# A change to a kernel

A Trainium2 kernel in Tile. Each change is traced through the code before it is run; then its result is given, and at the end why.

## The inputs

From the reference program:

~~~python
D_MODEL = 1024
BATCH = 1
SEQ = 256
DEPTH = 2
N_A_LAYERS = DEPTH // 2
N_B_LAYERS = DEPTH - N_A_LAYERS
HEAD_DIM = 64
N_HEADS_A = D_MODEL // HEAD_DIM
WIDTH_A = N_HEADS_A * HEAD_DIM
DECAY_LORA = 64
ICLR_LORA = 64
N_HEADS_B = D_MODEL // HEAD_DIM
WIDTH_B = N_HEADS_B * HEAD_DIM
MOBA_BLOCK = 256
MOBA_TOPK = 3
QUERY_CHUNK = 16
ROPE_THETA = 500000.0
ROPE_DIM = HEAD_DIM // 4
RMS_EPS = 1e-6
GN_EPS = 64e-5
NEG = -1e30
DEPTH_2 = 1
N_META = 16
EPS = 1e-6
BLOCK = 128
D_RNN = D_MODEL
RG_BLOCKS = 8
RG_BS = D_RNN // RG_BLOCKS
CONV_W = 4
RG_C = 8.0
MLA_HEADS = 16
Q_LORA = 384
KV_LORA = 256
QK_NOPE = 64
QK_ROPE = 32
V_DIM = 64
ROPE_BASE = 10000.0
PEER_HEADS = 8
PEER_NKEYS = 128
PEER_EXPERTS = PEER_NKEYS * PEER_NKEYS
PEER_QDIM = 256
PEER_TOPK = 16
IN_SIZES = (D_RNN, D_RNN, Q_LORA, KV_LORA, QK_ROPE, D_MODEL, D_MODEL)
IN_SPLITS = tuple(int(s) for s in np.cumsum(IN_SIZES)[:-1])
D_IN = int(sum(IN_SIZES))
_drawn_inputs = setup_inputs
def setup_inputs(seed=0):
    out = dict(first_inputs(seed))
    for name, value in second_inputs(seed + 1).items():
        if name != "x":
            out[name + "_2"] = value
    return out
def setup_inputs(seed=0):
    import zlib
    import numpy as np
    out = dict(_drawn_inputs(seed))
    spreads = {}
    factors = {'gn_w_a': 3.192,
     'gn_b_a': 3.029,
     'norm_kv': 5.745,
     'k_norm': 6.43,
     'norm_b': 5.958,
     'q_norm_b': 8.0,
     'norm1_g_2': 15.472,
     'rg_ba_2': 64.0,
     'rg_bx_2': 64.0,
     'q_norm_g_2': 34.015,
     'kv_norm_g_2': 41.901,
     'norm2_g_2': 121.979,
     'final_g_2': 183.979,
     'conv_b_2': 8.0}
    for name, (base, spread) in spreads.items():
        noise = np.random.default_rng([zlib.crc32(name.encode()), seed]).standard_normal(out[name].shape)
        drawn = base * np.exp(spread * noise) if base else spread * noise
        out[name] = jnp.asarray(drawn.astype(out[name].dtype))
    for name, factor in factors.items():
        out[name] = (out[name] * factor).astype(out[name].dtype)
    return out
~~~

## The kernel

This version passes the check below. Parts that the changes do not touch are left out, as marked.

~~~python
import math
from contextlib import ExitStack, nullcontext
from itertools import chain, cycle, zip_longest
import numpy as np
import concourse.bass as bass
import concourse.tile as tile
from concourse import mybir
from concourse._compat import with_exitstack
F32 = mybir.dt.float32
F32R = mybir.dt.float32r
F16 = mybir.dt.float16
U32 = mybir.dt.uint32
# ... lines 13 to 17 left out
P = 128
D = 1024
KT = D // P
T = 256
META = 16
TM = T + META
H = 16
HD = 64
CH = 64
NCH = T // CH
GW = 256
B = CH // 2
NU = 8
NB = H * NCH // 2
EXPMH = math.exp(-0.5)
TILES = ((0, P), (P, P))
TILESM = ((META, P), (META + P, P), (0, META))
DEBUG = None
# ... lines 36 to 44 stand in the diff
FB = 99
WU = 10
COLS = ["norm_a", "mu0", "mu1", "mu2", "mu3", "mu4", "mu5", "w0", "a0", "kk", "ka", "rk",
        "norm_kv", "norm_b", "norm1", "cw0", "cw1", "cw2", "cw3", "cb", "rg_ba", "rg_bx",
        "lam", "norm2"]
CIDX = {n: i for i, n in enumerate(COLS)}
def dump(tc, name, ap, dtype=F32):
    if DEBUG is None:
# ... lines 53 to 56 left out
class Ctx:
    pass
def hi_lo(nc, xh, xl, x, engine=None):
    nc.scalar.activation(xh, x, AF.Copy)
    return (engine or nc.vector).tensor_sub(xl, x, xh.bitcast(F32)).ins
def load_group(g, w, cols=GW, kt=KT, after=None):
    nc = g.nc
    wh = g.wsp.tile([P, kt, cols], F32R, tag="wh", name="wh")
    wl = g.wsp.tile([P, kt, cols], F32R, tag="wl", name="wl")
    step = min(kt, D // cols)
    for k in range(0, kt, step):
        ks = slice(k, min(kt, k + step))
        raw = g.wraw.tile([P, step, cols], F32, tag="raw", name="raw")[:, 0:ks.stop - k]
        nc.sync.dma_start(raw, w[:, ks])
# ... lines 71 to 91 stand in the diff
    return mm3(
        g.nc, out,
        lambda k: (xh[:, k, t0:t0 + nt], xl[:, k, t0:t0 + nt]),
        lambda k: (wh[:, k, :], wl[:, k, :]), kt)
def token_sums(nc, out, ones, sq, tiles, first, last):
    for j, (t0, nt) in enumerate(tiles):
        nc.tensor.matmul(out[0:nt, j:j + 1], sq[:, t0:t0 + nt], ones[:, 0:1], start=(first and j == 0), stop=last,
                         skip_group_check=True)
def rms_cols(g, pool, pst, squares, tiles, tag):
    nc = g.nc
    for i, sq in enumerate(squares):
        token_sums(nc, pst, g.ones, sq, tiles, i == 0, i == len(squares) - 1)
    m, y = (pool.tile([P, len(tiles)], F32, tag=tag + u, name=u) for u in ("ms", "rs"))
    whole = sum(nt == P for _, nt in tiles)
# ... lines 106 to 112 left out
def cols_to_rows(g, pool, ps, y, tiles, tag, bank="sm", bufs=2):
    pr = ps.tile([P, 512], F32, tag=bank, name="prow")
    for j, (t0, nt) in enumerate(tiles):
        dg = pool.tile([P, T], F32, tag=tag, name="dg", bufs=bufs)
# ... lines 117 to 120 left out
    V = nc.vector
    nc.scalar.activation(y, m, AF.Abs_reciprocal_sqrt)
    for _ in range(2):
# ... lines 124 to 126 left out
def residual_proj(g, ps, w_dram, zh, zl, xt, off=0, tag="mm"):
    def bank():
        return ps.tile([P, 512], F32, tag=tag, name="por")
# ... lines 130 to 144 left out
        xv = xt[:, 2 * q + f:2 * q + f + n, :]
        g.nc.vector.tensor_add(xv, xv, pv[:, f:f + n])
    g.next.tiles(2 * q)
def z_transposed(g, ps, z, zh, zl, q, tt, tag="sm", scale=1.0):
# ... lines 149 to 156 left out
def layer_a(g, a, xt, pxi, following):
    tc, nc = g.tc, g.nc
    V, S, G, PE = nc.vector, nc.scalar, nc.gpsimd, nc.tensor
    with ExitStack() as ctx:
        px = ctx.enter_context(tc.tile_pool(name="a_x", bufs=1))
# ... lines 162 to 183 left out
        r.psi = ctx.enter_context(tc.tile_pool(name="a_psi", bufs=1, space=PSUM, reuse_waits="tile"))
        r.pp = ctx.enter_context(tc.tile_pool(name="a_pp", bufs=1, space=PSUM, reuse_waits="tile"))
        ps = ctx.enter_context(tc.tile_pool(name="a_mm", bufs=2, space=PSUM, reuse_waits="tile"))
        pk = ctx.enter_context(tc.tile_pool(name="a_k", bufs=1, side="right", reuse_waits="tile"))
        r.pe = c_e.enter_context(tc.tile_pool(name="a_e", bufs=1, side="right"))
        turn = cycle(range(4))
# ... lines 190 to 194 left out
        pf = c_f.enter_context(tc.tile_pool(name="a_front", bufs=1, reuse_waits="tile"))
        hp = pf.tile([P, KT, T + 1], F32, tag="hp", name="hp")
        V.memset(hp[:, :, 0:1], 0.0)
        xx = pf.tile([P, KT, T], F32, tag="xx", name="xx")
        warm = ps.tile([P, 512], F32, tag="mm", name="warm")
        def warm_up(n, by):
            for _ in range(n):
                PE.matmul(warm[:, 0:P], g.ones, by, start=True, stop=True)
        warm_up(12, g.ones)
        for k in range(0, KT, 2):
            S.activation(xx[:, k:k + 2, :], xt[:, k:k + 2, :], AF.Square)
            if 0 < k < KT - 2:
                V.tensor_add(xx[:, k:k + 2, :], xx[:, k:k + 2, :], xx[:, k - 2:k, :])
        V.tensor_add(xx[:, KT - 4, :], xx[:, KT - 4, :], xx[:, KT - 3, :])
# ... lines 209 to 216 stand in the diff
        rb = cols_to_rows(g, pf, ps, rs, TILES, "xi", "mm", 4)[:, 0:T]
        warm_up(WU, xx[:, KT - 1, 0:P])
        seen = set()
        def normed(k):
            if k not in seen:
# ... lines 222 to 250 stand in the diff
            S.activation(dst[:, 2 * q:2 * q + 2, :], p.rearrange("p (f t) -> p f t", f=2), AF.Copy)
        def first_two(dst, x):
# ... lines 253 to 275 stand in the diff
                                    lambda k: [t[:, k, :] for t in x])
            S.activation(r.kr[:, 1, 2 * q:2 * q + 2, :], p.rearrange("p (f t) -> p f t", f=2), AF.Copy)
        def tok(name, q, x, put):
            w = load_group(g, a[name][q])
            p = ps.tile([P, 512], F32, tag="mm", name="pt")
            for tt in range(2):
                yield from in_parts(p[:, tt * GW:(tt + 1) * GW], lambda k: [t[:, k, tt * P:(tt + 1) * P] for t in x],
                                    lambda k: [t[:, k, :] for t in w])
            put(q, p)
        def value(q, p):
            S.activation(r.gt[:, q].rearrange("p t c -> p (t c)"), p, AF.Copy)
        def spread(q):
            for par in range(2):
                r0 = par * 64
                S.activation(r.vu[r0:r0 + 64, 4 * q:4 * q + 4, par::2, :].rearrange("p h c d -> p c h d"),
                             r.gt[r0:r0 + 64, q].rearrange("p t (h d) -> p t h d", h=4), AF.Copy)
        def gate(q, p):
            pv = p.rearrange("p (t c) -> p t c", t=2)
# ... lines 294 to 316 stand in the diff
        def place(q):
            return pxi.tile([P, 4, NCH, 2, CH], F32, tag=("xih", "xil")[q % 2], name="am")
        ams = [place(0), place(1)]
        def scores(q):
            gr[q] = Ctx()
            gr[q].am = ams.pop(0) if ams else place(q)
            yield from products(g, r, q, kb[q], gr[q].am, nb)
        def keys(q):
            kb[q] = yield from prep(g, r, q)
        def main():
            yield from keys(0)
            for q in range(4):
                for _ in zip_longest(scores(q), keys(q + 1) if q < 3 else ()):
                    yield
        kb = {}
        run([query(0, x)])
        def values():
            for q in range(4):
# ... lines 335 to 346 stand in the diff
        pv = ctx.enter_context(tc.tile_pool(name="a_v", bufs=1, side="right", reuse_waits="tile"))
        r.vu = pv.tile([P, H, NCH, HD], F32, name="vu")
        r.rr = pv.tile([P, NB, 2, B], F32, name="rr")
# ... lines 350 to 356 stand in the diff
        for q in range(4):
            spread(q)
        c_f.close()
        po = ctx.enter_context(tc.tile_pool(name="a_o", bufs=1, reuse_waits="tile"))
        r.p3 = ctx.enter_context(tc.tile_pool(name="a_3", bufs=2, reuse_waits="tile"))
# ... lines 362 to 364 left out
        def steps(q0, c, n):
# ... lines 366 to 376 left out
        def gated():
            for q in range(4):
                yield from tok("wa_g", q, xg, gate)
                with tc.issue_after(r.pow) if r.pow else nullcontext():
# ... lines 381 to 387 stand in the diff
        def outs(q0, tt):
            if not zs:
                zs.append(1)
                r.zh = pxi.tile([P, KT, T], F32R, tag="xih", name="zh")
                r.zl = pxi.tile([P, KT, T], F32R, tag="xil", name="zl")
            with tc.issue_after(r.gated), tc.issue_after(r.chain):
# ... lines 394 to 400 left out
        def out_proj(q, k0):
            g.lo = (V, V) if k0 else (G, V)
            wh, wl = load_group(g, a["wa_o"][q][:, k0:k0 + 4], kt=4)
            if q not in pw:
                pw[q] = r.pp.tile([P, 512], F32, tag=f"p{q}", name="po") if q < 2 else \
                    ps.tile([P, 512], F32, tag="mm", name="po")
            for f in range(2):
                n = 0
                for k in range(4):
                    hi, lo = (t[:, k, f * P:(f + 1) * P] for t in (wh, wl))
# ... lines 411 to 427 left out
        g.lo = G, V
# ... lines 429 to 436 left out
        g.next = following()
# ... lines 438 to 440 left out
        g.lo = V, V
def key_norms(g, r, ps, pool):
    nc = g.nc
    V, S, PE = nc.vector, nc.scalar, nc.tensor
    pn = ps.tile([P, 512], F32, tag="mm", name="pn")
    for k in range(KT):
        sq = pool.tile([P, T], F32, tag=("sg", "aa")[k % 2], name="ksq")
# ... lines 448 to 452 left out
def prep(g, r, q):
    nc, pe = g.nc, r.pe
    V, S, G, PE = nc.vector, nc.scalar, nc.gpsimd, nc.tensor
# ... lines 456 to 462 left out
    sg, aa = et("sg"), et("aa")
# ... lines 464 to 470 left out
        S.activation(dst, dst, AF.Identity, scale=0.5, bias=r.half)
    yield
    sc, sp, spp = et("sc"), et("sp"), et("spp")
# ... lines 474 to 483 left out
    S.activation(gs, gs, AF.Exp, scale=-EXPMH)
    G.tensor_mul(r.gm[:, 2 * q:2 * q + 2], gs[:, :, :, None].to_broadcast([P, 2, NCH - 1, 2]),
                 g.sel2[:, None, None, :].to_broadcast([P, 2, NCH - 1, 2]))
    S.activation(e2, sp, AF.Exp, scale=EXPMH)
    S.activation(e0, spp, AF.Exp, scale=-EXPMH)
    S.activation(e1, sp, AF.Exp, scale=-EXPMH)
# ... lines 490 to 513 left out
    for tt in range(2):
# ... lines 515 to 520 left out
def run(steps, turns=True):
    for _ in zip_longest(*steps) if turns else chain(*steps):
# ... lines 523 to 525 left out
    V, S, PE = nc.vector, nc.scalar, nc.tensor
    for h in range(4):
        f, hp = h // 2, (h % 2) * 64
# ... lines 529 to 549 left out
    V, S = nc.vector, nc.scalar
# ... lines 551 to 557 left out
        parts = []
        for n, cols in enumerate((slice(j + 1, cut), slice(cut, B)) if j < B - HALF else (slice(j + 1, B),)):
            w = cols.stop - cols.start
            t = pf.tile([P, 2 * T], F32, tag="xi", name="t", bufs=4)[:, 0:j * w].rearrange("p (i c) -> p i c", i=j)
            V.tensor_mul(t, nt[:, j, 0:j, None].to_broadcast([P, j, w]), x[:, j:j + 1, cols].to_broadcast([P, j, w]))
            parts.append((t, cols))
        for t, cols in parts:
# ... lines 565 to 576 left out
    S, PE = nc.scalar, nc.tensor
    am = gr[q].am
    y = r.p3.tile([P, NU, B], F32, tag="y", name="y")
    py, px = (r.psi.tile([P, 512], F32, tag=f"i{q % 2}", name="pi")[:, 0:NU * B].rearrange("p (u s) -> p u s", u=NU)
              for _ in range(2))
    at = [(64 - par * 64, h, 2 * cp + par, h * 2 + cp) for h in range(4) for cp in range(2) for par in range(2)]
# ... lines 583 to 595 left out
    nc, p3 = g.nc, r.p3
    V, S, G, PE = nc.vector, nc.scalar, nc.gpsimd, nc.tensor
# ... lines 598 to 603 left out
        return pool.tile([P, 512], F32, tag=tag, name="pl")
# ... lines 605 to 644 left out
    G = g.nc.gpsimd
# ... lines 646 to 651 left out
    for tt in range(2):
# ... lines 653 to 661 left out
    V, S, G = g.nc.vector, g.nc.scalar, g.nc.gpsimd
    def small(tag):
        return r.p3.tile([P, 8], F32, tag=tag, name=tag, bufs=4)
    yv = py.rearrange("p (h d) -> p h d", h=8)
    st, mn, vr, va, rs = (small(u) for u in ("st", "mn", "vr", "va", "rsy"))
# ... lines 667 to 677 left out
    V = g.nc.vector
# ... lines 679 to 682 left out
class Scaled:
    def __init__(self, g, pool, x, col, n, tags):
        self.g, self.x, self.col = g, x, col
        self.pair = tuple(pool.tile([P, KT, n], F32R, tag=t, name=t) for t in tags[0:2])
        self.sq = pool.tile([P, KT, n], F32, tag=tags[2], name="sq") if len(tags) > 2 else None
    def tiles(self, k0):
        g, nc = self.g, self.g.nc
        for k in range(k0, k0 + 2):
            x, (xh, xl) = self.x[:, k, :], (t[:, k, :] for t in self.pair)
            self.last = nc.scalar.activation(xh, x, AF.Copy, scale=g.col(self.col, k)).ins
            nc.vector.scalar_tensor_tensor(xl, x, g.col(self.col, k), xh.bitcast(F32), ALU.mult, ALU.subtract)
        if self.sq is not None:
            sq = self.sq[:, k0:k0 + 2, :]
            nc.scalar.activation(sq, self.x[:, k0:k0 + 2, :], AF.Square)
            if k0:
                nc.gpsimd.tensor_add(sq, sq, self.sq[:, k0 - 2:k0, :])
    def whole(self):
        for k in range(0, KT, 2):
            self.tiles(k)
        return self
def side_by_side(nc, outs, stat, mov, order=None):
    for ks, which in order or ((range(KT), range(len(outs))),):
        for k in ks:
            for i in which:
                out, fresh = outs[i]
                (sh, sl), (mh, ml) = stat(k, i), mov(k, i)
                for n, (m, v) in enumerate(((sh, mh), (sh, ml), (sl, mh))):
                    last = nc.tensor.matmul(out, m, v, start=(k == n == 0 and fresh), stop=(k == KT - 1 and n == 2),
                                            skip_group_check=True)
    return last.ins
def halves(p):
    return [(p[:, f * T:(f + 1) * T], f == 0) for f in range(2)]
def layer_b(g, a, xt, pxi, following):
    tc, nc, g.ahead = g.tc, g.nc, 0
    V, S, G, PE = nc.vector, nc.scalar, nc.gpsimd, nc.tensor
    with ExitStack() as ctx:
        ps = ctx.enter_context(tc.tile_pool(name="b_ps", bufs=2, space=PSUM, reuse_waits="tile"))
        px = ctx.enter_context(tc.tile_pool(name="b_x", bufs=1, reuse_waits="tile"))
        p2 = ctx.enter_context(tc.tile_pool(name="b_2", bufs=2, reuse_waits="tile"))
# ... lines 722 to 729 left out
        first = ps.tile([P, 512], F32, tag="mm", name="pj")
        done = side_by_side(nc, halves(first), lambda k, tt: [t[:, k, tt * P:(tt + 1) * P] for t in xkv],
                            lambda k, tt: [t[:, k, :] for t in w])
        first, after = [(first, done)], [g.next.last]
        rs = rms_cols(g, px, ps.tile([P, 512], F32, tag="sm", name="pst"), [g.next.sq[:, k, :] for k in (KT - 2, KT - 1)], TILES, "n")
        xb = Scaled(g, pxi, xt, "norm_b", T, ("xih", "xil")).whole().pair
        g.ahead = 30
        zh = pxi.tile([P, KT, T], F32R, tag="xih", name="zh")
        zl = pxi.tile([P, KT, T], F32R, tag="xil", name="zl")
# ... lines 739 to 742 left out
            p = ps.tile([P, 512], F32, tag="mm", name="pj")
# ... lines 744 to 751 left out
            sq = p2.tile([P, 2, GW], F32, tag="sq", name="sq")
            S.activation(sq, t, AF.Square)
            ss = p2.tile([P, 8], F32, tag="ss", name="ss")
# ... lines 755 to 771 left out
            pt = ps.tile([P, 512], F32, tag="sm", name="pt")
# ... lines 773 to 807 left out
                pS = ps.tile([P, 512], F32, tag="sc", name="pS")
# ... lines 809 to 823 left out
                pp = ps.tile([P, 512], F32, tag="sm", name="pp")
# ... lines 825 to 845 left out
        for _ in projections(0, group):
# ... lines 847 to 851 left out
        g.next = following()
# ... lines 853 to 855 left out
    V, G = nc.vector, nc.gpsimd
# ... lines 857 to 862 left out
    nc.scalar.activation(z, ab, AF.Exp, scale=-1.0)
# ... lines 864 to 877 left out
def layer_c(g, a, ht):
    tc, nc, g.ahead = g.tc, g.nc, 20
    V, S, G, PE = nc.vector, nc.scalar, nc.gpsimd, nc.tensor
    with ExitStack() as ctx:
        ps = ctx.enter_context(tc.tile_pool(name="c_ps", bufs=2, space=PSUM, reuse_waits="tile"))
        px = ctx.enter_context(tc.tile_pool(name="c_x", bufs=1, reuse_waits="tile"))
        p4 = ctx.enter_context(tc.tile_pool(name="c_4", bufs=4, reuse_waits="tile"))
        def pair():
            hi = p4.tile([P, KT, T], F32R, tag="pair", name="hi")
            lo = p4.tile([P, KT, T], F32R, tag="pair", name="lo")
            return hi, lo
# ... lines 889 to 892 left out
        first = load_group(g, a["wc_x"][0])
        xg = g.next.pair
# ... lines 895 to 904 left out
        mixed = px.tile([P, KT, T], F32, name="mixed")
# ... lines 906 to 916 left out
        with ExitStack() as c2:
            pr = c2.enter_context(tc.tile_pool(name="c_1", bufs=1, reuse_waits="tile"))
# ... lines 919 to 968 left out
            sq = pr.tile([P, KT, TM], F32, name="sq")
# ... lines 970 to 1034 left out
            pk = bank("mm")
# ... lines 1036 to 1042 left out
            for q in range(4):
                feature_gate("wc_g", q, gat)
                if q % 2:
                    last = decays(q // 2)
            halves = [slice(0, 4), slice(4, 8)]
            with tc.issue_after(last):
                for hs in halves:
                    last = S.activation(sq[:, hs], sq[:, hs], AF.Sqrt, bias=tiny).ins
# ... lines 1051 to 1054 left out
            with tc.issue_after(last):
                for hs in halves:
                    last = S.activation(gat[:, hs], gat[:, hs], AF.Gelu_apprx_tanh).ins
# ... lines 1058 to 1062 left out
        p2 = ctx.enter_context(tc.tile_pool(name="c_2", bufs=2, reuse_waits="tile"))
        zz = pair()
        def out_proj(name, q, x):
            w = load_group(g, a[name][q])
            p = bank("mm")
            for f in range(2):
                proj_feat(g, p[:, f * T:(f + 1) * T], w, x, f, T)
            return p
        for q in range(4):
            mla_heads(g, a, q, ps, p2, cqn, ckn, lrs, kvr, kro, tabq, maskn, zz)
            feature_gate("wc_ga", q, gat)
            gq = gat[:, 2 * q:2 * q + 2, :]
# ... lines 1075 to 1080 stand in the diff
            mq, gq = mixed[:, qs, :], gat[:, qs, :]
            V.scalar_tensor_tensor(gq, gq, 1.0, two(out_proj("wc_ao", q, zz)), ALU.add, ALU.mult)
            V.tensor_add(mq, mq, gq)
            S.activation(mx[0][:, qs, :], mq, AF.Copy, scale=0.5)
            V.scalar_tensor_tensor(mx[1][:, qs, :], mq, 0.5, mx[0][:, qs, :].bitcast(F32), ALU.mult, ALU.subtract)
        g.next = Ctx()
        g.next.tiles = lambda _: None
        residual_proj(g, ps, a["wc_o"], mx[0], mx[1], ht, META)
def mla_heads(g, a, q, ps, p2, cqn, ckn, lrs, kvr, kro, tabq, maskn, zz):
    tc, nc = g.tc, g.nc
    V, S, G, PE = nc.vector, nc.scalar, nc.gpsimd, nc.tensor
    QD = 96
    sc = -float(QD) ** -0.5
    def bank(tag, **kw):
        return ps.tile([P, 512], F32, tag=tag, name="m_" + tag, **kw)
    wu = load_group(g, a["wc_uq"][q], cols=4 * QD, kt=3)
    qt = p2.tile([P, 2, 4, QD], F32, tag="qt", name="qt")
    for tt in range(2):
# ... lines 1099 to 1120 left out
    for tt in range(2):
# ... lines 1122 to 1124 left out
    for tt in range(2):
# ... lines 1126 to 1144 left out
    for h in range(4):
        pS = bank("sc")
        sm = s4[:, h]
        mx = p2.tile([P, 2], F32, tag="mx", name="mx")
        for tt, (o, w, _) in enumerate(spans):
            PE.matmul(pS[:, o:o + w], qT[:, h, tt * P:(tt + 1) * P], kT[:, h, 0:w], start=True, stop=True)
        for tt, (o, w, m) in enumerate(spans):
            V.tensor_tensor_reduce(out=sm[:, o:o + w], in0=pS[:, o:o + w], in1=maskn[:, m:m + w],
                                   scale=sc, scalar=3e38, op0=ALU.add, op1=ALU.min, accum_out=mx[:, tt:tt + 1])
        for tt, (o, w, _) in enumerate(spans):
            S.activation(sm[:, o:o + w], sm[:, o:o + w], AF.Exp, scale=-1.0, bias=mx[:, tt:tt + 1],
                         accum_out=sums[:, tt, h:h + 1])
# ... lines 1157 to 1161 left out
        for tt in range(2):
# ... lines 1163 to 1169 left out
    for tt in range(2):
# ... lines 1171 to 1173 left out
    for tt in range(2):
# ... lines 1175 to 1177 left out
    z = p2.tile([P, 2, GW], F32, tag="z", name="z")
    V.tensor_mul(z.rearrange("p t (h d) -> p (t h) d", h=4), po.rearrange("p (u d) -> p u d", u=8),
                 ri[:, :, None].to_broadcast([P, 8, HD]))
    for tt in range(2):
        z_transposed(g, ps, z[:, tt, :], zz[0], zz[1], q, tt)
NK = 128
PH = 8
# ... lines 1185 to 1190 stand in the diff
    xt = ht[:, :, META:]
    with ExitStack() as ctx:
        px = ctx.enter_context(tc.tile_pool(name="d_x", bufs=1, reuse_waits="tile"))
        pk = ctx.enter_context(tc.tile_pool(name="d_k", bufs=2, reuse_waits="tile"))
# ... lines 1195 to 1206 stand in the diff
        dots = px.tile([P, 2, PH, TOPK], F32, name="dots")
        acc = [pv.tile([P, D], F32, name=f"acc{tt}") for tt in range(2)]
        def residual(tt):
            for k in range(KT):
# ... lines 1211 to 1248 stand in the diff
            V.max_index(idx[:, 0:8], vals[:, 0:8], src)
            rest = pk.tile([P, n], F32, tag=tag, name="rest")
            V.match_replace(out=rest, in_to_replace=vals[:, 0:8], in_values=src, imm_value=-3e38)
            V.max(out=vals[:, 8:16], in_=rest)
            V.max_index(idx[:, 8:16], vals[:, 8:16], rest)
        def select(tt, h, to):
            tv = pk.tile([P, 2, TOPK], F32, tag="tv", name="tv")
            iv = pk.tile([P, 2, TOPK], U32, tag="iv", name="iv")
# ... lines 1257 to 1263 stand in the diff
                V.tensor_add(cand[:, o:o + (r1 - r0) * n].rearrange("p (a b) -> p a b", b=n),
                             tv[:, 0, r0:r1, None].to_broadcast([P, r1 - r0, n]),
                             tv[:, 1, None, 0:n].to_broadcast([P, r1 - r0, n]))
            top16(ts, se, cand, "rc")
            yield
            ivf = pk.tile([P, 2, TOPK], F16, tag="ivf", name="ivf")
            V.tensor_copy(ivf, iv)
            su = pk.tile([P, 4, TOPK], U32, tag="su", name="su")
            for j, (n, op) in enumerate(((4, ALU.logical_shift_right), (2, ALU.logical_shift_right),
                                         (15, ALU.bitwise_and), (12, ALU.bitwise_and))):
                V.tensor_scalar(su[:, j], se, n, None, op)
            sf = pk.tile([P, 4, TOPK], F16, tag="sf", name="sf")
            V.tensor_copy(sf, su)
            V.scalar_tensor_tensor(sf[:, 0], sf[:, 1], -12.0, sf[:, 0], ALU.add, ALU.max)
            V.scalar_tensor_tensor(sf[:, 3], sf[:, 0], 4.0, sf[:, 3], ALU.is_ge, ALU.mult)
            V.tensor_sub(sf[:, 1], sf[:, 2], sf[:, 3])
            eq = pk.tile([P, 2, TOPK, TOPK], F16, tag="eq", name="eq")
            V.tensor_tensor(eq, rank, sf[:, 0:2, :, None].to_broadcast([P, 2, TOPK, TOPK]), ALU.is_equal)
            V.tensor_mul(eq, eq, ivf[:, :, None, :].to_broadcast([P, 2, TOPK, TOPK]))
            ix = pk.tile([P, 2, TOPK], F32, tag="ix", name="ix")
            V.tensor_reduce(ix, eq, AX.X, ALU.add)
# ... lines 1285 to 1293 stand in the diff
        def gather(b, s):
            r = ring.tile([P, 2 * D], F32, tag="uv", name="uv")
            G.indirect_dma_start(r, None, a["uv"], bass.IndirectOffsetOnAxis(ap=b.idx[:, s:s + 1], axis=0))
            return r
# ... lines 1298 to 1363 stand in the diff
    g.wraw = g.wpools.enter_context(tc.tile_pool(name="wraw", bufs=3, side="right"))
    g.wsp = g.wpools.enter_context(tc.tile_pool(name="wsp", bufs=2, side="right"))
    g.ident = cp.tile([P, P], F32, name="ident")
    nc.sync.dma_start(g.ident, a["ident"])
    g.cols = cp.tile([P, len(COLS) * KT], F32, name="cols")
    nc.sync.dma_start(g.cols, a["cols"])
# ... lines 1370 to 1373 left out
    g.col = lambda n, k: g.cols[:, CIDX[n] * KT + k:CIDX[n] * KT + k + 1]
# ... lines 1375 to 1396 left out
def constants():
# ... lines 1398 to 1407 left out
    parts = dict(ident32=ident32, sel2=sel2, sel=sel.reshape(P, KT * H), maskA=mask_a, scanm=scanm)
# ... lines 1409 to 1414 left out
def pack_w(w, cols=GW):
# ... lines 1416 to 1419 left out
def pack(i):
# ... lines 1421 to 1428 left out
    vec = dict(norm_a=i["norm_a"][0], w0=i["w0_a"][0], a0=i["a0_a"][0], kk=i["kk_a"][0], ka=i["ka_a"][0],
               rk=i["rk_a"][0].reshape(D), norm_kv=i["norm_kv"], norm_b=i["norm_b"][0], norm1=i["norm1_g_2"][0],
               cb=i["conv_b_2"][0], rg_ba=i["rg_ba_2"][0], rg_bx=i["rg_bx_2"][0], lam=i["rg_lambda_2"][0],
               norm2=i["norm2_g_2"][0])
# ... lines 1433 to 1446 left out
    wq, wg = np.split(i["w_in_b"][0], 2, axis=1)
# ... lines 1448 to 1475 left out
def hybrid_kernel(ctx, tc, a):
    px = ctx.enter_context(tc.tile_pool(name="resid", bufs=1))
    ht = px.tile([P, KT, TM], F32, name="ht")
    for k in range(0, KT, 2):
        tc.nc.sync.dma_start(ht[:, k:k + 2, META:], a["xT"][:, k:k + 2])
# ... lines 1481 to 1493 stand in the diff
    from concourse.bass_utils import run_bass_kernel_spmd as _run
    nc = _bacc.Bacc("TRN2", target_bir_lowering=False, num_devices=1)
    arrays, args = {}, {}
    for name, arr in pack(inputs).items():
        arrays[f"in_{name}"] = arr
        args[name] = nc.dram_tensor(f"in_{name}", arr.shape, mybir.dt.from_np(arr.dtype), kind="ExternalInput").ap()
    args["out"] = nc.dram_tensor("out_0_dram", (P, 2, D), F32, kind="ExternalOutput").ap()
# ... lines 1501 to 1505 left out
~~~

## The check

Each version is built for the chip and then run in the instruction-level simulator with its race detector on. The run must end, and the outputs must be finite and agree with the reference within bounds. A version can fail by a data race, a semaphore race, a deadlock, NaN or inf, wrong values, a read of memory that it has not written, or a refusal by the build. The simulator fills memory that was never written with NaN and refuses most reads of bytes that still belong to an earlier tile. Tile gives a tile its slot at its first write; tiles of one tag take their slots in the order in which the code first writes them, while other ready work may be reordered; a deadlock over slots is found when the kernel is built.

## Change 1, to the kernel above

~~~diff
--- before.py
+++ after.py
@@ -36,9 +36,6 @@
 LAG = 3
 YB = 2
 LO = 1
-I0 = 0
-I1 = 0
-I2 = 1
 NF = 2
 HALF = 5
 FA = 6
@@ -71,21 +68,21 @@
         with g.tc.high_priority(offset=g.ahead), g.tc.issue_after(after) if after else nullcontext():
             hi_lo(nc, wh[:, ks], wl[:, ks], raw, g.lo[k // step % 2])
     return wh, wl
+def load_plain(g, w, cols=GW, kt=KT):
+    t = g.wsp.tile([P, kt, cols], F32, tag=next(g.turn), name="wp")
+    for k in range(0, kt, 4):
+        g.nc.sync.dma_start(t[:, k:k + 4], w[:, k:k + 4])
+    return (t,)
+def terms(s, m):
+    return [(s[0], m[0])] if len(s) == 1 else [(s[0], m[0]), (s[0], m[1]), (s[1], m[0])]
 def mm3(nc, out, stat, mov, kt):
-    n = 0
     for k in range(kt):
-        sh, sl = stat(k)
-        mh, ml = mov(k)
-        for s, m in ((sh, mh), (sh, ml), (sl, mh)):
-            last = nc.tensor.matmul(out, s, m, start=(n == 0), stop=(n == 3 * kt - 1))
-            n += 1
+        ops = terms(stat(k), mov(k))
+        for n, (s, m) in enumerate(ops):
+            last = nc.tensor.matmul(out, s, m, start=(k == n == 0), stop=(k == kt - 1 and n == len(ops) - 1))
     return last.ins
 def proj_feat(g, out, w, x, f, n, kt=KT, width=P):
-    wh, wl = w
-    xh, xl = x
-    mm3(g.nc, out,
-        lambda k: (wh[:, k, f * P:f * P + width], wl[:, k, f * P:f * P + width]),
-        lambda k: (xh[:, k, 0:n], xl[:, k, 0:n]), kt)
+    mm3(g.nc, out, lambda k: [t[:, k, f * P:f * P + width] for t in w], lambda k: [t[:, k, 0:n] for t in x], kt)
 def proj_tok(g, out, w, x, t0, nt, kt=KT):
     wh, wl = w
     xh, xl = x
@@ -209,8 +206,7 @@
         rs = rms_cols(g, pf, ps.tile([P, 512], F32, tag="mm", name="pst"),
                       [xx[:, k, :] for k in (KT - 2, KT - 1, KT - 4)], TILES, "n")
         warm_up(8, xx[:, KT - 1, 0:P])
-        g.lo = V, G
-        first = [load_group(g, a["wa_k"][0])]
+        first = [load_plain(g, a["wa_k"][u]) for u in range(2)]
         nc.sync.dma_start(cst, a["cst"])
         nc.sync.dma_start(g.selT, a["selT"])
         nc.sync.dma_start(r.lora, a["lora_a"])
@@ -222,29 +218,27 @@
                 seen.add(k)
                 V.scalar_tensor_tensor(hp[:, k, 1:T + 1], xt[:, k, :], g.col("norm_a", k), rb, ALU.mult, ALU.mult)
                 G.tensor_sub(xx[:, k, :], hp[:, k, 0:T], hp[:, k, 1:T + 1])
-        def mixed(i, steps, E=V):
-            for k, n in steps:
-                xi = pf.tile([P, 2, T], F32, tag="xi", name="xi", bufs=4)[:, 0:n]
-                if E is G:
-                    mu = g.cols[:, CIDX[f"mu{i}"] * KT + k:CIDX[f"mu{i}"] * KT + k + n, None].to_broadcast([P, n, T])
-                    G.tensor_mul(xi, xx[:, k:k + n], mu)
-                    G.tensor_add(xi, xi, hp[:, k:k + n, 1:T + 1])
-                else:
-                    for j in range(k, min(k + 2 * n, KT)):
-                        normed(j)
-                    for j in range(n):
-                        V.scalar_tensor_tensor(xi[:, j, :], xx[:, k + j, :], g.col(f"mu{i}", k + j),
-                                               hp[:, k + j, 1:T + 1], ALU.mult, ALU.add)
-                yield k, n, xi
-        def pair(parts, E=V, pool=pxi, tags=("xih", "xil")):
-            xh, xl = (pool.tile([P, KT, T], F32R, tag=t, name=t) for t in tags)
-            for k, n, xi in parts:
-                hi_lo(nc, xh[:, k:k + n], xl[:, k:k + n], xi, E)
-                yield xh, xl
-        def mix(i, E=V):
-            return list(pair(mixed(i, ((k, 2) for k in range(0, KT, 2)), E), E))[-1]
+        def mix(i, tag):
+            x = pxi.tile([P, KT, T], F32, tag=tag, name="xm")
+            for k in range(KT):
+                for j in range(k, min(k + 2, KT)):
+                    normed(j)
+                V.scalar_tensor_tensor(x[:, k, :], xx[:, k, :], g.col(f"mu{i}", k), hp[:, k, 1:T + 1], ALU.mult, ALU.add)
+            return (x,)
+        def mixed(i):
+            for k in range(0, KT, 2):
+                xi = pf.tile([P, 2, T], F32, tag="xi", name="xi", bufs=4)
+                for j in range(2):
+                    V.scalar_tensor_tensor(xi[:, j, :], xx[:, k + j, :], g.col(f"mu{i}", k + j), hp[:, k + j, 1:T + 1],
+                                           ALU.mult, ALU.add)
+                yield k, xi
+        def pair(parts, pool, tags):
+            x = tuple(pool.tile([P, KT, T], F32R, tag=t, name=t) for t in tags)
+            for k, xi in parts:
+                hi_lo(nc, x[0][:, k:k + 2], x[1][:, k:k + 2], xi)
+            return x
         def feat(name, q, dst, x, w=None):
-            w = w or load_group(g, a[name][q])
+            w = w or load_plain(g, a[name][q])
             p = ps.tile([P, 512], F32, tag="mm", name="pf")
             for f in range(2):
                 proj_feat(g, p[:, f * T:(f + 1) * T], w, x, f, T)
@@ -253,23 +247,20 @@
             p = [ps.tile([P, 512], F32, tag="mm", name="pf") for _ in range(2)]
             for k, u, f in sorted(((k, u, f) for k in range(KT) for u, f in ((0, 0), (0, 1), (1, 0))),
                                   key=lambda t: (t[0] + LAG * t[1], t)):
-                wh, wl = (t[:, k, f * P:(f + 1) * P] for t in first[u])
-                xh, xl = (t[:, k, :] for t in x)
-                for n, (m, v) in enumerate(((wh, xh), (wh, xl), (wl, xh))):
-                    PE.matmul(p[u][:, f * T:(f + 1) * T], m, v, start=(k == n == f == 0),
-                              stop=(k == KT - 1 and n == 2), skip_group_check=True)
+                PE.matmul(p[u][:, f * T:(f + 1) * T], first[u][0][:, k, f * P:(f + 1) * P], x[0][:, k, :],
+                          start=(k == f == 0), stop=(k == KT - 1), skip_group_check=True)
             proj_feat(g, p[1][:, T:2 * T], first[1], x, 1, T)
             for u in range(2):
                 S.activation(dst[:, 2 * u:2 * u + 2, :], p[u].rearrange("p (f t) -> p f t", f=2), AF.Copy)
         def in_parts(out, stat, mov):
             for k in range(KT):
-                (sh, sl), (mh, ml) = stat(k), mov(k)
-                for n, (m, v) in enumerate(((sh, mh), (sh, ml), (sl, mh))):
-                    PE.matmul(out, m, v, start=(k == n == 0), stop=(k == KT - 1 and n == 2))
+                ops = terms(stat(k), mov(k))
+                for n, (s, m) in enumerate(ops):
+                    PE.matmul(out, s, m, start=(k == n == 0), stop=(k == KT - 1 and n == len(ops) - 1))
                 if k % 2:
                     yield
         def query(q, x):
-            w = load_group(g, a["wa_r"][q])
+            w = load_plain(g, a["wa_r"][q])
             p = ps.tile([P, 512], F32, tag="mm", name="pf")
             for f in range(2):
                 yield from in_parts(p[:, f * T:(f + 1) * T], lambda k: [t[:, k, f * P:(f + 1) * P] for t in w],
@@ -294,23 +285,18 @@
             gv = r.gt[:, q]
             S.activation(gv, pv, AF.Tanh, scale=0.5)
             r.gated = V.scalar_tensor_tensor(gv, gv, 1.0, pv, ALU.add, ALU.mult).ins
-        for i, x in enumerate(pair(mixed(2, ((0, 1), (1, 1), (2, 2), (4, 2), (6, 2))))):
-            if i == 1:
-                g.lo = V, V
-                first.append(load_group(g, a["wa_k"][1]))
-                g.lo = G, V
+        x = mix(2, "xih")
         first_two(r.kr[:, 0], x)
         for q in (2, 3):
             feat("wa_k", q, r.kr[:, 0], x)
-        wh, wl = load_group(g, a["wa_s"], cols=P)
-        for i, (j, fn) in enumerate(((1, AF.Tanh), (4, AF.Copy))):
-            x = mix(j)
+        w = load_plain(g, a["wa_s"], cols=P)
+        for i, (j, fn, tag) in enumerate(((1, AF.Tanh, "xil"), (4, AF.Copy, "xih"))):
+            x = mix(j, tag)
             pl = ps.tile([P, 512], F32, tag="mm", name="pl")
-            mm3(nc, pl[0:64, 0:T], lambda k: (wh[:, k, i * 64:i * 64 + 64], wl[:, k, i * 64:i * 64 + 64]),
-                lambda k: (x[0][:, k, :], x[1][:, k, :]), KT)
+            mm3(nc, pl[0:64, 0:T], lambda k: (w[0][:, k, i * 64:i * 64 + 64],), lambda k: (x[0][:, k, :],), KT)
             S.activation(r.lx[i * 64:i * 64 + 64, :], pl[0:64, 0:T], fn)
         key_norms(g, r, ps, r.pe)
-        x = mix(0)
+        x = mix(0, "xil")
         gr = {}
         r.kbt = pk.tile([P, 4, 2, NCH, P], F32, name="kbt")
         nb = pk.tile([P, NB, B], F32, tag="nb", name="nb")
@@ -335,12 +321,11 @@
                 yield from tok("wa_v", q, xv, value)
         fill = chain(*(query(q, x) for q in (1, 2, 3)), values())
         for i, _ in enumerate(main()):
-            if i == I1:
-                xg = mix(5, V)
-            if i == I0:
-                parts = list(mixed(3, ((k, 2) for k in range(0, KT, 2)), V))
-            if i == I2:
-                xv = list(pair(parts, V, pf, ("xx", "hp")))[-1]
+            if i == 0:
+                parts = list(mixed(3))
+                xg = pair(mixed(5), pxi, ("xih", "xil"))
+                xv = pair(parts, pf, ("xx", "hp"))
+                g.lo = V, G
             for _ in range(2 if i < FA else 1 if i < FB else 0):
                 next(fill, None)
         c_e.close()
@@ -350,7 +335,6 @@
         for par in range(2):
             o = 64 - par * 64
             G.memset(r.vu[o:o + 64, :, par::2, :], 0.0)
-            g.lo = {0: (V, V), 1: (G, G), 2: (V, G), 3: (G, V)}[LO]
             G.memset(r.rr[o + B:o + 2 * B, :, 0, :], 0.0)
         inverses(g, r, pv, pk, pf, nb)
         run([fill])
@@ -381,7 +365,7 @@
                     gates(g, r, q, pv, po, a["gn_b"])
         r.pow = None
         fill = gated()
-        g.lo = {0: (V, V), 1: (G, G), 2: (V, G), 3: (G, V)}[LO]
+        g.lo = V, V
         def y_bank(q0, tt):
             ys[q0, tt] = r.pp.tile([P, 512], F32, tag=f"p{2 + tt}", name="py")
         yc = {}
@@ -1075,6 +1059,7 @@
             S.activation(gq, gq, AF.Tanh, scale=0.5)
             mq = mixed[:, 2 * q:2 * q + 2, :]
             V.scalar_tensor_tensor(mq, mq, 1.0, two(out_proj("wc_ro", q, hg)), ALU.add, ALU.mult)
+        g.wq = [query_weight(g, a, h) for h in range(3)]
         mx = pair()
         for q in range(4):
             qs = slice(2 * q, 2 * q + 2)
@@ -1185,6 +1170,18 @@
 TOPK = 16
 RING = 9
 AHEAD = 7
+def query_weight(g, a, h):
+    if h < 3:
+        t = g.pxg.tile([P, KT, TM], F32, tag=("xsq", "xgh", "xgl")[h], name="wq")[:, :, 0:GW]
+        parts = [(slice(k, k + 4), t[:, k:k + 4]) for k in (0, 4)]
+    elif h < 7:
+        t = g.wsp.tile([P, KT, GW], F32, tag=("wh", "wl")[h % 2], name="wq")
+        parts = [(slice(k, k + 4), t[:, k:k + 4]) for k in (0, 4)]
+    else:
+        parts = [(slice(k, k + 4), g.wraw.tile([P, 4, GW], F32, tag="raw", name="wq")) for k in (0, 4)]
+    for ks, t in parts:
+        g.nc.sync.dma_start(t, a["wd_q"][h][:, ks])
+    return [t for _, t in parts]
 def layer_d(g, a, ht, wpools):
     tc, nc, g.ahead = g.tc, g.nc, 0
     V, S, G, PE = nc.vector, nc.scalar, nc.gpsimd, nc.tensor
@@ -1195,12 +1192,16 @@
         ring = ctx.enter_context(tc.tile_pool(name="d_ring", bufs=RING, reuse_waits="tile"))
         ps = ctx.enter_context(tc.tile_pool(name="d_ps", bufs=2, space=PSUM, reuse_waits="tile"))
         pv = ctx.enter_context(tc.tile_pool(name="d_pv", bufs=1, space=PSUM, reuse_waits="tile"))
+        kys = px.tile([P, 2, NK], F32, name="kys")
+        nc.sync.dma_start(kys, a["keysT"])
+        g.wq += [query_weight(g, a, h) for h in range(3, 5)]
         iota = px.tile([P, TOPK], F32, name="iota")
         nc.sync.dma_start(iota, a["iota"])
         gain = {}
         for n in ("norm2_b", "final_b"):
             gain[n] = px.tile([P, D], F32, name=n)
             nc.sync.dma_start(gain[n], a[n])
+        g.wq += [query_weight(g, a, h) for h in range(5, PH)]
         rank = px.tile([P, 2, TOPK, TOPK], F16, name="rank")
         G.tensor_copy(rank, iota[:, None, None, :].to_broadcast([P, 2, TOPK, TOPK]))
         xtok = [px.tile([P, D], F32, name=f"xtok{tt}") for tt in range(2)]
@@ -1211,38 +1212,46 @@
                 PE.matmul(acc[tt][:, k * P:(k + 1) * P], xt[:, k, tt * P:(tt + 1) * P], g.ident, start=(k % 4 == 0),
                           stop=False, skip_group_check=True)
         pf = ctx.enter_context(tc.tile_pool(name="d_f", bufs=1, reuse_waits="tile"))
-        sc = pf.tile([P, 2, PH, 2, NK], F32, name="sc")
-        xg = Scaled(g, pf, xt, "norm2", T, ("xgh", "xgl", "xsq")).whole()
-        xg, sq = xg.pair, xg.sq
-        kys = pf.tile([P, 2, NK], F32, name="kys")
-        nc.sync.dma_start(kys, a["keysT"])
-        def queries(h):
-            w = load_group(g, a["wd_q"][h])
-            p = ps.tile([P, 512], F32, tag="mm", name="pq")
-            side_by_side(nc, halves(p), lambda k, f: [t[:, k, f * P:(f + 1) * P] for t in w],
-                         lambda k, f: [t[:, k, :] for t in xg])
-            return p
-        ahead = [queries(0)]
+        later = pf.tile([P, PH, 2, NK], F32, name="sc1")
+        sc = {}
+        xg = pf.tile([P, KT, T], F32, name="xg")
+        sq = ring.tile([P, 2 * D], F32, tag="uv", name="sq").rearrange("p (k t) -> p k t", k=KT)
+        for k in range(0, KT, 2):
+            for j in range(k, k + 2):
+                V.tensor_scalar(xg[:, j, :], xt[:, j, :], g.col("norm2", j), None, ALU.mult)
+            S.activation(sq[:, k:k + 2, :], xt[:, k:k + 2, :], AF.Square)
+            if k:
+                G.tensor_add(sq[:, k:k + 2, :], sq[:, k:k + 2, :], sq[:, k - 2:k, :])
+        def queries(h, to, tiles=slice(0, T)):
+            w, n = g.wq[h], tiles.stop - tiles.start
+            to.append(ps.tile([P, 512], F32, tag="mm", name="pq"))
+            p = to[-1]
+            for k in range(KT):
+                for f in range(2):
+                    PE.matmul(p[:, f * n:(f + 1) * n], w[k // 4][:, k % 4, f * P:(f + 1) * P], xg[:, k, tiles],
+                              start=(k == f == 0), stop=(k == KT - 1), skip_group_check=True)
+                yield
+        ahead = []
+        for _ in queries(0, ahead, slice(0, P)):
+            pass
         rs = rms_cols(g, px, ps.tile([P, 512], F32, tag="sm", name="pst"), [sq[:, k, :] for k in (KT - 2, KT - 1)], TILES, "d")
-        residual(0)
-        def scores(h):
-            q = pf.tile([P, 2, T], F32, tag="q", name="q", bufs=2)
-            S.activation(q, ahead.pop(0).rearrange("p (f t) -> p f t", f=2), AF.Copy)
-            if h < PH - 1:
-                ahead.append(queries(h + 1))
+        def scores(h, tiles=(0, 1)):
+            n = P * len(tiles)
+            q = pf.tile([P, 2, T], F32, tag="q", name="q", bufs=2)[:, :, 0:n]
+            S.activation(q, ahead.pop(0)[:, 0:2 * n].rearrange("p (f t) -> p f t", f=2), AF.Copy)
             p = ps.tile([P, 512], F32, tag="sm", name="psc")
-            for tt in range(2):
+            for j in range(len(tiles)):
                 for f in range(2):
-                    o = (tt * 2 + f) * NK
-                    PE.matmul(p[:, o:o + NK], q[:, f, tt * P:(tt + 1) * P], kys[:, f, :], start=True, stop=True)
-            for tt in range(2):
-                S.activation(sc[:, tt, h].rearrange("p f n -> p (f n)"), p[:, tt * 2 * NK:(tt + 1) * 2 * NK], AF.Copy,
-                             scale=rs[:, tt:tt + 1])
+                    o = (j * 2 + f) * NK
+                    done = PE.matmul(p[:, o:o + NK], q[:, f, j * P:(j + 1) * P], kys[:, f, :], start=True, stop=True)
+            for j, tt in enumerate(tiles):
+                sc[tt, h] = later[:, h] if tt else pf.tile([P, 2, NK], F32, tag="sc0", name="sc0", bufs=3)
+                S.activation(sc[tt, h].rearrange("p f n -> p (f n)"), p[:, j * 2 * NK:(j + 1) * 2 * NK], AF.Copy)
+            return done.ins
         def token_rows(tt):
             for j in range(2):
                 js = slice(j * 512, (j + 1) * 512)
-                V.scalar_tensor_tensor(xtok[tt][:, js], acc[tt][:, js], rs[:, tt:tt + 1], gain["norm2_b"][:, js],
-                                       ALU.mult, ALU.mult)
+                V.tensor_mul(xtok[tt][:, js], acc[tt][:, js], gain["norm2_b"][:, js])
         def top16(vals, idx, src, tag):
             n = src.shape[-1]
             V.max(out=vals[:, 0:8], in_=src)
@@ -1257,7 +1266,7 @@
             ts = pk.tile([P, TOPK], F32, tag="ts", name="ts")
             se = pk.tile([P, TOPK], U32, tag="se", name="se")
             for f in range(2):
-                top16(tv[:, f], iv[:, f], sc[:, tt, h, f, :], "rs")
+                top16(tv[:, f], iv[:, f], sc[tt, h][:, f, :], "rs")
                 yield
             cand = pk.tile([P, 112], F32, tag="cand", name="cand")
             for r0, r1, n, o in ((0, 4, TOPK, 0), (4, TOPK, 4, 64)):
@@ -1285,9 +1294,9 @@
             to.idx = pk.tile([P, TOPK], U32, tag="idx", name="idx")
             V.scalar_tensor_tensor(to.idx, ix[:, 0], float(NK), ix[:, 1], ALU.mult, ALU.add)
             nm, sm = (pk.tile([P, 1], F32, tag=u, name=u) for u in ("nm", "esm"))
-            V.tensor_scalar(nm, ts[:, 0:1], -1.0, None, ALU.mult)
+            V.tensor_scalar(nm, ts[:, 0:1], rs[:, tt:tt + 1], -1.0, ALU.mult, ALU.mult)
             to.e = pk.tile([P, TOPK], F32, tag="ex", name="ex", bufs=3)
-            S.activation(to.e, ts, AF.Exp, bias=nm, accum_out=sm)
+            S.activation(to.e, ts, AF.Exp, scale=rs[:, tt:tt + 1], bias=nm, accum_out=sm)
             V.reciprocal(sm, sm)
             S.activation(to.e, to.e, AF.Copy, scale=sm)
             yield
@@ -1298,66 +1307,88 @@
         def expert(b, s, r):
             junk = pk.tile([P, D], F32, tag="junk", name="junk", bufs=1)
             d = dots[:, b.tt, b.h, s:s + 1]
-            V.tensor_tensor_reduce(out=junk, in0=r[:, 0:D], in1=xtok[b.tt], scale=1.0, scalar=0.0, op0=ALU.mult,
-                                   op1=ALU.add, accum_out=d)
+            done = V.tensor_tensor_reduce(out=junk, in0=r[:, 0:D], in1=xtok[b.tt], scale=1.0, scalar=0.0,
+                                          op0=ALU.mult, op1=ALU.add, accum_out=d)
             gl, cf = (pk.tile([P, 1], F32, tag=u, name=u, bufs=4) for u in ("gl", "cf"))
-            S.activation(gl, d, AF.Gelu_apprx_tanh)
+            S.activation(gl, d, AF.Gelu_apprx_tanh, scale=rs[:, b.tt:b.tt + 1])
             S.activation(cf, gl, AF.Copy, scale=b.e[:, s:s + 1])
             dg = pk.tile([P, P], F32, tag="dg", name="dg", bufs=3)
             S.activation(dg, g.ident, AF.Copy, scale=cf)
             for j in range(2):
-                PE.matmul(acc[b.tt][:, j * 512:(j + 1) * 512], dg, r[:, D + j * 512:D + (j + 1) * 512], start=False,
-                          stop=(b.h == PH - 1 and s == TOPK - 1), skip_group_check=True)
-        def close(tt):
-            ss, m, y = (px.tile([P, 1], F32, name=f"{u}{tt}") for u in ("fss", "fm", "fy"))
-            o = pk.tile([P, D], F32, tag="out", name="o", bufs=1)
-            S.activation(o, acc[tt], AF.Square, accum_out=ss)
-            V.tensor_scalar(m, ss, 1.0 / D, 1e-6, ALU.mult, ALU.add)
+                summed = PE.matmul(acc[b.tt][:, j * 512:(j + 1) * 512], dg, r[:, D + j * 512:D + (j + 1) * 512],
+                                   start=False, stop=(b.h == PH - 1 and s == TOPK - 1), skip_group_check=True)
+            return done.ins, summed.ins
+        def squares(tt):
+            ss, m = px.tile([P, 2], F32, name=f"fss{tt}"), px.tile([P, 1], F32, name=f"fm{tt}")
+            junk = pk.tile([P, D], F32, tag="junk", name="junk", bufs=1)
+            for j in range(2):
+                js = slice(j * 512, (j + 1) * 512)
+                S.activation(junk[:, js], acc[tt][:, js], AF.Square, scale=D ** -0.5, accum_out=ss[:, j:j + 1])
+            V.tensor_scalar(m, ss[:, 0:1], ss[:, 1:2], 1e-6, ALU.add, ALU.add)
+            return m
+        def close(tt, m):
+            y = px.tile([P, 1], F32, name=f"fy{tt}")
             G.tensor_tensor(y, m, g.mhalf[:, 0:1], ALU.pow)
+            o = ring.tile([P, 2 * D], F32, tag="uv", name="o")[:, 0:D]
             for j in range(2):
                 js = slice(j * 512, (j + 1) * 512)
                 V.scalar_tensor_tensor(o[:, js], acc[tt][:, js], y, gain["final_b"][:, js], ALU.mult, ALU.mult)
                 nc.sync.dma_start(a["out"][:, tt, js], o[:, js])
         order = [(tt, h) for tt in range(2) for h in range(PH)]
-        scores(0)
-        token_rows(0)
-        todo, waiting = [], []
-        for i, (tt, h) in enumerate(order):
-            b = Ctx()
-            b.tt, b.h = tt, h
-            if i == 0:
-                for _ in select(tt, h, b):
-                    pass
-                nxt = None
-            else:
-                for _ in nxt[1]:
-                    pass
-                b = nxt[0]
-            if i + 1 < len(order):
-                n = Ctx()
-                n.tt, n.h = order[i + 1]
-                if i + 1 < PH:
-                    scores(i + 1)
-                nxt = n, select(n.tt, n.h, n)
-                if i == 2:
-                    residual(1)
-                    token_rows(1)
+        units = [Ctx() for _ in order]
+        for b, (b.tt, b.h) in zip(units, order):
+            b.steps = select(b.tt, b.h, b)
+        waiting, last = [], None
+        def behind(i):
+            return tc.issue_after(last[i]) if last else nullcontext()
+        done = scores(0, (0,))
+        for _ in units[0].steps:
+            pass
+        with tc.issue_after(done):
+            residual(0)
+            token_rows(0)
+            for _ in queries(1, ahead):
+                pass
+            scores(1)
+            for _ in queries(0, ahead, slice(P, T)):
+                pass
+            scores(0, (1,))
+        for i, b in enumerate(units):
+            then = units[i + 1] if i + 1 < len(units) else None
+            asked = queries(i + 2, ahead) if i + 2 < PH else iter(())
+            for _ in b.steps:
+                pass
+            if i == 1:
+                residual(1)
+                token_rows(1)
             for s in range(TOPK):
                 waiting.append((b, s, gather(b, s)))
-                if s % 4 == 1 and nxt:
-                    next(nxt[1], None)
+                if s % 3 == 0 and then:
+                    with behind(0):
+                        next(then.steps, None)
+                if s % 2:
+                    with behind(1):
+                        next(asked, None)
                 if len(waiting) > AHEAD:
-                    expert(*waiting.pop(0))
-            if i == PH:
-                close(0)
+                    last = expert(*waiting.pop(0))
+            if i + 2 < PH:
+                for _ in asked:
+                    pass
+                with behind(1):
+                    scores(i + 2)
+            if i == PH + 2:
+                m0 = squares(0)
+            if i == PH + 4:
+                close(0, m0)
         for w in waiting:
             expert(*w)
-        close(1)
+        close(1, squares(1))
         wpools.close()
 def setup(ctx, tc, a):
     g = Ctx()
     g.tc, g.nc, g.ahead = tc, tc.nc, 0
     g.lo = (tc.nc.vector, tc.nc.vector)
+    g.turn = cycle(("wh", "wl"))
     nc = g.nc
     cp = ctx.enter_context(tc.tile_pool(name="const", bufs=1))
     g.wpools = ExitStack()
@@ -1481,13 +1512,12 @@
     g = setup(ctx, tc, a)
     tc.nc.sync.dma_start(ht[:, :, 0:META], a["metaT"])
     xt = ht[:, :, META:]
-    with ExitStack() as c1:
-        with ExitStack() as c2:
-            pxi = c2.enter_context(tc.tile_pool(name="pairs", bufs=3, reuse_waits="tile"))
-            layer_a(g, a, xt, pxi, lambda: Scaled(g, pxi, xt, "norm_kv", T, ("xih", "xil", "xih")))
-            pxg = c1.enter_context(tc.tile_pool(name="c_xg", bufs=1, side="right", reuse_waits="tile"))
-            layer_b(g, a, xt, pxi, lambda: Scaled(g, pxg, ht, "norm1", TM, ("xgh", "xgl", "xsq")))
-        layer_c(g, a, ht)
+    with ExitStack() as c2:
+        pxi = c2.enter_context(tc.tile_pool(name="pairs", bufs=3, reuse_waits="tile"))
+        layer_a(g, a, xt, pxi, lambda: Scaled(g, pxi, xt, "norm_kv", T, ("xih", "xil", "xih")))
+        g.pxg = g.wpools.enter_context(tc.tile_pool(name="c_xg", bufs=1, side="right", reuse_waits="tile"))
+        layer_b(g, a, xt, pxi, lambda: Scaled(g, g.pxg, ht, "norm1", TM, ("xgh", "xgl", "xsq")))
+    layer_c(g, a, ht)
     layer_d(g, a, ht, g.wpools)
 def kernel(**inputs):
     import concourse.bacc as _bacc
~~~

### Trace

1. The diff, hunk by hunk.
 - Constants `I0`, `I1`, `I2` go.
 - `load_plain` takes one F32 tile of a `wsp` tag from `g.turn`; `terms` gives one or three products; `mm3` and `proj_feat` use it.
 - Layer A front: `first` becomes two plain loads.
 - `mix(i, tag)` makes one F32 `pxi` tile; `mixed(i)` makes four `xi` tiles; `pair` is no longer a generator.
 - `first_two`, `in_parts`, `query`: one product per k.
 - `mix` calls for 2, 1, 4, 0 use `xih`, `xil`, `xih`, `xil`.
 - The `main()` loop: at `i == 0` it does `parts`, then `xg`, then `xv`, then sets `g.lo`.
 - Two `g.lo` settings change.
 - Layer C prefetches three `wd_q` weights; `query_weight` uses `pxg`, `wsp` and `wraw`.
 - Layer D: unscaled scores, `sc` tiles (`sc0`, three slots, and `later`), `rs` folded into Exp and Gelu, a new order of units, `squares`/`close`.
 - `setup` adds `g.turn`; `hybrid_kernel` moves `pxg` to `g.wpools`.

2. Plain weights. `t = g.wsp.tile([P, kt, cols], F32, tag=next(g.turn)...)`: 8·256·4 = 8192 bytes, equal to an F32R `wh` tile, so the tags do not grow. `wa_k[0]` takes `wh`, `wa_k[1]` `wl`, `wa_k[2]` `wh`, `wa_k[3]` `wl`: two tiles of each tag, with `bufs=2`. `wa_s` takes a third `wh`. Does it wait for something behind it? It waits for the last reader of `wa_k[0]`, the matmuls of `first_two`, which need only `x` and `first`. No cycle. `w[0]` is filled by DMA for k 0–3 and 4–7 before any matmul, so every byte read is written.

3. `first_two`. Matmuls go to `p[u]`, with `start=(k == f == 0)`. For u=0, f=0, k=0 has the start flag; the f=1 columns then find cleared bits and overwrite, as the Trainium skill's PSUM page describes for disjoint columns after one `first_mm`. For u=1 the start comes at f=0, k=0, and `proj_feat` on `p[1][:, T:2 * T]` runs afterwards with its own start at k=0. Does that second start destroy the first group? It clears bits, not data, and the f=0 group of u=1 is finished by then in issue order. It closes.

4. `pxi` slots, three per tag, 8 KiB each. `xih`: mix 2, mix 4, `place(0)`. `xil`: mix 1, mix 0, `place(1)`. Next comes `xg` on both tags: its high half needs the slot of mix 2 or mix 4, and its low half that of mix 1 or mix 0. Mix 2, 4 and 1 feed `first_two`/`feat` and the two `pl` products, none of which depends on `xg`. Slots come free.

5. The `xi` tag in the `main()` loop. The lines at `i == 0`:
 `parts = list(mixed(3))`
 `xg = pair(mixed(5), pxi, ("xih", "xil"))`
 `xv = pair(parts, pf, ("xx", "hp"))`
 `mixed` runs k = 0, 2, 4, 6 and each trip allocates `pf.tile([P, 2, T], F32, tag="xi", name="xi", bufs=4)`. First trip of `mixed(3)`: tile 1, k=0. Middle, k=4: tile 3. Last, k=6: tile 4. `list` runs all four before any consumer is written, so all four slots hold `parts[0..3]`. The earlier `xi` tiles from `cols_to_rows` share the tag but can be released before this.

6. Next, `mixed(5)`, first trip: tile 5 of `xi`, first written by the `scalar_tensor_tensor` that reads `xx[:, 0, :]` and `hp[:, 0, 1:T + 1]`. It needs a slot given back by one of `parts`. Who reads `parts[0]`? Only `hi_lo(nc, x[0][:, k:k + 2], x[1][:, k:k + 2], xi)` in the third line. So tile 5 waits for that `hi_lo`. May the `hi_lo` be scheduled ahead of the `mixed(5)` work, as ready work may be?

7. That `hi_lo` writes `x[0]`, a new tile `pf.tile([P, KT, T], F32R, tag="xx")`, and `x[1]` with tag `hp`. `pf` is `tile_pool(name="a_front", bufs=1, ...)`, and the original `xx` and `hp` were allocated without their own `bufs`, so each tag has one slot. The first write of the new `xx` tile therefore needs the old `xx` released, and release depends on all accessors of the old tile. Those accessors include `mixed(5)`: at k=0, 2, 4, 6 it reads `xx[:, k + j, :]` and `hp[:, k + j, 1:T + 1]`. So `hi_lo(parts[0])` waits for all four trips of `mixed(5)`.

8. The circle, link by link: `mixed(5)` trip k=0 → an `xi` slot → a reader of `parts` → the new `xx` slot → the end of every read of old `xx` → `mixed(5)` trip k=0. Could another `xi` tile give a slot? All four are `parts`, and no reader of `parts` precedes `xv`. Could `reuse_waits="tile"` help? Nothing printed gives it extra slots, and the shortage is one of slots. Could the scheduler put `mixed(5)` before `mixed(3)`? Tiles of one tag are first written in code order, so tiles 1–4 take the slots first. Neither order opens.

9. Why the earlier order did not close the circle. There `xg = mix(5, V)` stood before `parts = list(...)`, so the `xi` tiles of 5 were consumed by `hi_lo` into `pxi` before those of 3 filled the slots, and `xv` at `i == 1` only waited for reads already done. The diff swaps the first two lines.

10. Remaining places, briefly.
 - `g.wq`: three `pxg` tiles reuse `xsq`, `xgh`, `xgl`, which wait for layer C's own reads. h=3..6 use `wl`, `wh`, `wl`, `wh` of `wsp`, and h=7 two `raw` slots out of three, all filled by DMA before `queries` reads them; h=7's `t` of shape 4×256 fits `raw`.
 - `sc`: `sc[0, h]` rotates over three `sc0` slots. Unit h's `select` is the last reader and `scores(h + 2)` is written after unit h is consumed, so at most three are live. Unscaled scores keep their order because `rs` is a positive per-token factor, and Exp gets `scale` and `nm` with `rs`.
 - `close` takes an `uv` ring slot for `o`, freed by an earlier expert; `squares` divides by D through `scale=D ** -0.5`.
 No second fault shows in the printed lines.

11. Weighing. The cycle of steps 5–8 follows from code order and slot counts alone, so it is met on every schedule, and before any numerical result exists. The expectation is that the scheduler finds no slot for the first `xi` tile of `mixed(5)` and a deadlock over slots is reported while the kernel is built.

Verdict before the run: it deadlocks (chance of passing: 3 in 100).

### Result

The version deadlocked.

~~~text
DeadlockException: Deadlock detected!
Tile xx_450 (needed by I-452, InstActivation from kernel.py::57) is waiting for a slot of tag 'xx' (without tag= or offset=, a tile's tag is its name) of pool 'a_front' (bufs=1); all of that tag's slots are held by xx_123.
Tile xi_430 (needed by I-431, InstTensorScalarPtr from kernel.py::232) is waiting for a slot of tag 'xi' (without tag= or offset=, a tile's tag is its name) of pool 'a_front' (bufs=4); all of that tag's slots are held by xi_416, xi_419, xi_422, xi_425.
Tile pp_575 (needed by I-579, InstMatmult from kernel.py::477) is waiting for a slot of tag 'p0' of pool 'a_pp' (bufs=1); all of that tag's slots are held by pp_531.
Tile aa_601 (needed by I-602, InstTensorScalarPtr from kernel.py::493) is waiting for a slot of tag 'aa' (without tag= or offset=, a tile's tag is its name) of pool 'a_e' (bufs=1); all of that tag's slots are held by aa_538.
Tile pp_619 (needed by I-620, InstMatmult from kernel.py::529) is waiting for a slot of tag 'p3' of pool 'a_pp' (bufs=1); all of that tag's slots are held by pp_555.
Tile pp_633 (needed by I-634, InstMatmult from kernel.py::529) is waiting for a slot of tag 'p1' of pool 'a_pp' (bufs=1); all of that tag's slots are held by pp_588.
Tile wh_1210 (needed by I-1214, InstActivation from kernel.py::57) is waiting for a slot of tag 'wh' (without tag= or offset=, a tile's tag is its name) of pool 'wsp' (bufs=2); all of that tag's slots are held by wh_809, wh_939.
Tile raw_1276 (needed by I-1277, InstDMACopy from kernel.py::67) is waiting for a slot of tag 'raw' (without tag= or offset=, a tile's tag is its name) of pool 'wraw' (bufs=3); all of that tag's slots are held by raw_1212, raw_1216, raw_1272.
If the tiles on a line above must be live at the same time, raise bufs= for their tag or give some of them another tag.
  line 1531, in kernel: with tile.TileContext(nc) as tc:
~~~

## Trying a fix

Steps 5 to 8 found it: `xi_430` is tile 5, needed by `mixed(5)`; `xi_416`, `xi_419`, `xi_422`, `xi_425` are `parts`; `xx_450` awaits `xx_123`. The two lines only need exchanging, so that `pair` drains `mixed(5)` before `parts` fills the four slots.

~~~diff
--- before.py
+++ after.py
@@ -323,6 +323,6 @@
         for i, _ in enumerate(main()):
             if i == 0:
+                xg = pair(mixed(5), pxi, ("xih", "xil"))
                 parts = list(mixed(3))
-                xg = pair(mixed(5), pxi, ("xih", "xil"))
                 xv = pair(parts, pf, ("xx", "hp"))
                 g.lo = V, G
~~~

Each `xi` tile of `mixed(5)` now goes to `hi_lo` into `pxi`, and only then do the four of `mixed(3)` fill the tag. All reads of the old `xx` and `hp` precede `xv` and wait for nothing in it. The slot count is unchanged. The remaining risk is a fault hidden so far: a race or wrong value in layer D's new order. Chance of passing: 85 in 100.

The patched version passed the check.

The run confirms that exchanging the two lines clears the deadlock, and the patched version passes the check; it was not run on a chip. The patch cures the fault for the check. No slot count, tag or later line is altered, and all that is given up is the order of those two lines in the change. The layer D risks named in the forecast did not show in this check.

## Why change 1 failed

The deciding rule comes from the code's slot counts together with Tile's rule for tags: a tile gets its slot at its first write, and tiles of one tag are first written in code order. The scheduler therefore cannot let `mixed(5)` go ahead of `parts`. Before change 1 these lines were protected because `xg = mix(5, V)` stood before `parts = list(...)`, and its `hi_lo` wrote into `pxi`, which needs neither `xx` nor `hp`.

On a chip. The build stops while the instructions are being ordered, so no program exists and nothing reaches a chip.

The trace in hindsight. Steps 5 to 8 decided it, and they hold. Step 4 is wrong on the order: it counts `place(0)` and `place(1)` as holding slots before `xg`, but those tiles are first written under `scores`, after the work at `i == 0`. By first write `xg` takes the third slot of each tag, and the step's conclusion that the slots suffice stands. Step 1 gives `in_parts` one product per k, though `terms` still gives it three for pairs such as `xv` and `xg`, and more than two `g.lo` settings go or change; neither bears on the verdict. Step 10's "`rs` is a positive per-token factor" rests partly on left-out lines of `rms_cols`. The patched version differs from the failing one only in the order of two lines, so its pass bears out, as far as the check goes, the conclusions of steps 2, 3, 4 and 10: plain weights, the starts in `first_two`, the `pxi` slots, and layer D. The trace named no second fault, and none showed.

To carry over. When a change collects a generator of tiles into a list before their consumer, count the tag's slots against the list, and check whether work placed between the list and its consumer needs that same tag while the consumer in turn waits for this work, whether for its result or, as here, for the slot of a tile that this work still reads.
